# A change to a kernel

A Trainium2 kernel in raw Bass. Each change is traced through the code before it is run; then its result is given, and at the end why.

## The inputs

From the reference program:

~~~python
D_MODEL = 1024
BATCH = 1
SEQ = 512
DEPTH = 2
DEC_BATCH = 8
DEC_SEQ = 4
PAST_LEN = 4096
PAGE_SIZE = 128
N_MIXERS = 2
N_GLA = (DEPTH + 1) // 2
N_HGRN = DEPTH // 2
CHUNK = 64
GLA_HEADS = 4
GLA_KEY_DIM = D_MODEL // 2
GLA_VAL_DIM = D_MODEL
GLA_DK = GLA_KEY_DIM // GLA_HEADS
GLA_DV = GLA_VAL_DIM // GLA_HEADS
GLA_GATE_RANK = 16
GLA_GATE_NORM = 16.0
HGRN_EXPAND = 128
HGRN_HEADS = D_MODEL // HGRN_EXPAND
HGRN_F_DIM = D_MODEL
HGRN_I_DIM = D_MODEL
HGRN_DF = HGRN_F_DIM // HGRN_HEADS
HGRN_DI = HGRN_I_DIM // HGRN_HEADS
D_FF = 2816
PLE_DIM = 256
RMS_EPS = 1e-6
kernel_name = 'hybrid_gla_hgrn2_macaron_step'
_drawn_inputs = setup_inputs
def setup_inputs(seed: int = 0) -> dict:
    key = jax.random.key(seed)
    ks = iter(jax.random.split(key, 40))
    nrm = lambda shape, scale: jax.random.normal(next(ks), shape, jnp.float32) * scale
    gain = lambda shape: 1.0 + nrm(shape, 0.02)
    D = D_MODEL
    gla_in_w = 2 * GLA_KEY_DIM + 2 * GLA_VAL_DIM + GLA_GATE_RANK
    hgrn_in_w = 2 * HGRN_F_DIM + 2 * HGRN_I_DIM
    return {
        'x_prompt': nrm((BATCH, SEQ, D), 1.0),
        'x_sample': nrm((DEC_BATCH, DEC_SEQ, D), 1.0),
        'state_gla': nrm((N_GLA, DEC_BATCH, GLA_HEADS, GLA_DK, GLA_DV), 0.5),
        'state_hgrn': nrm((N_HGRN, DEC_BATCH, HGRN_HEADS, HGRN_DF, HGRN_DI), 0.5),
        'p_prompt': nrm((DEPTH, BATCH, SEQ, PLE_DIM), 1.0),
        'p_sample': nrm((DEPTH, DEC_BATCH, DEC_SEQ, PLE_DIM), 1.0),
        'ffn1_norm': gain((DEPTH, D)),
        'ffn1_w_gu': nrm((DEPTH, D, 2 * D_FF), D ** -0.5),
        'ffn1_w_down': nrm((DEPTH, D_FF, D), D_FF ** -0.5),
        'mix_norm': gain((DEPTH, D)),
        'gla_w_in': nrm((N_GLA, D, gla_in_w), D ** -0.5),
        'gla_w_gk_up': nrm((N_GLA, GLA_GATE_RANK, GLA_KEY_DIM), GLA_GATE_RANK ** -0.5),
        'gla_b_gk': nrm((N_GLA, GLA_KEY_DIM), 0.1),
        'gla_gn': gain((N_GLA, GLA_DV)),
        'gla_w_out': nrm((N_GLA, GLA_VAL_DIM, D), GLA_VAL_DIM ** -0.5),
        'hgrn_w_in': nrm((N_HGRN, D, hgrn_in_w), D ** -0.5),
        'hgrn_gn': gain((N_HGRN, HGRN_DI)),
        'hgrn_w_out': nrm((N_HGRN, HGRN_I_DIM, D), HGRN_I_DIM ** -0.5),
        'hgrn_lower_bounds': nrm((DEPTH, HGRN_F_DIM), 0.1),
        'ffn2_norm': gain((DEPTH, D)),
        'ffn2_w_gu': nrm((DEPTH, D, 2 * D_FF), D ** -0.5),
        'ffn2_w_down': nrm((DEPTH, D_FF, D), D_FF ** -0.5),
        'ple_norm': gain((DEPTH, D)),
        'ple_w_gate': nrm((DEPTH, D, D), D ** -0.5),
        'ple_w_proj': nrm((DEPTH, PLE_DIM, D), PLE_DIM ** -0.5),
        'final_norm': gain((D,)),
    }
def setup_inputs(seed=0):
    import zlib
    import numpy as np
    out = dict(_drawn_inputs(seed))
    spreads = {}
    factors = {'ffn1_norm': 3.729,
     'gla_gn': 15.034,
     'hgrn_gn': 57.296,
     'ffn2_norm': 6.566,
     'ple_norm': 64.0,
     'final_norm': 7.773}
    for name, (base, spread) in spreads.items():
        noise = np.random.default_rng([zlib.crc32(name.encode()), seed]).standard_normal(out[name].shape)
        drawn = base * np.exp(spread * noise) if base else spread * noise
        out[name] = __import__('jax').numpy.asarray(drawn.astype(out[name].dtype))
    for name, factor in factors.items():
        out[name] = (out[name] * factor).astype(out[name].dtype)
    return out
~~~

## The kernel

This version passes the check below. Parts that the changes do not touch are left out, as marked.

~~~python
from contextlib import ExitStack
import concourse.bass as bass
from concourse import mybir
ALU = mybir.AluOpType
ACT = mybir.ActivationFunctionType
F32 = mybir.dt.float32
F32R = mybir.dt.float32r
U32 = mybir.dt.uint32
P = 128
D = 1024
KT_D = D // P
T_PROMPT = 512
N_SEQ, T_SEQ = 8, 4
T_SAMPLE = N_SEQ * T_SEQ
T = T_PROMPT + T_SAMPLE
HALF = T // 2
F_FF = 2816
NF = F_FF // P
PLE = 256
EPS = 1e-6
RING = 4
UNIT = 1024
ROW_GN = 9 * KT_D
ROW_BGK = ROW_GN + 3
ROW_LB = ROW_BGK + 4
VROWS = ROW_LB + 2 * KT_D
# ... lines 27 to 33 stand in the diff
NCH = T_PROMPT // CHUNK
LEVELS = 7
REP = P // T_SAMPLE
LASTTILE = T - P
SROW = P - T_SAMPLE
# ... lines 39 to 44 left out
START = {}
# ... lines 46 to 79 left out
        self.norm = 1 if self.gla else 5
# ... lines 81 to 104 left out
def _build(nc, a, o, ctx):
    def sb(name, shape, dt=F32, where=ctx):
        return where.enter_context(nc.sbuf_tensor(name, shape, dt))
    ps = ctx.enter_context(nc.psum_tensor("ps", [P, 8, 512], F32))
    psf = ps[:].rearrange("p b n -> p (b n)")
    H = sb("h_resid", [P, KT_D, T])
    UH = sb("u_high", [P, KT_D, T], F32R)
    UL = sb("u_low", [P, KT_D, T], F32R)
    RAW = sb("w_raw", [P, RING, UNIT])
    WH = sb("w_high", [P, RING, UNIT], F32R)
    WL = sb("w_low", [P, RING, UNIT], F32R)
# ... lines 116 to 124 left out
    rstd = sb("rstd", [P, T])
    rstdT = sb("rstd_tok", [P, 5])
    ssq = sb("ssq", [P, T])
    tG = sb("t_gate", [P, T])
    tU = sb("t_up", [P, T])
    DEC = sb("decay_chunk", [P, 4, NCH])
    DECS = sb("decay_seq", [P, 4, N_SEQ])
    with ExitStack() as region:
# ... lines 133 to 138 stand in the diff
        YT = sb("y_tok", [P, 5, D], F32, region)
    with ExitStack() as region:
# ... lines 141 to 146 left out
    with ExitStack() as region:
        OHB = sb("o_high_b", [P, 4, T], F32R, region)
    with ExitStack() as region:
        Q = sb("q", [P, 4 * T], F32, region)
        K = sb("k", [P, 4 * T], F32, region)
# ... lines 152 to 180 left out
    with ExitStack() as region:
# ... lines 182 to 184 left out
    ROWS = rstd[0:VROWS, 0:P]
    gains = vecs[:, 0:ROW_GN].rearrange("p (e m) -> p e m", m=KT_D)
    def gain_row(e):
        return 2 * (e % 4) + e // 4 if e < 8 else 8
    gn = vecs[:, ROW_GN:ROW_GN + 3]
    bgk = vecs[:, ROW_BGK:ROW_BGK + 4]
    lbr = vecs[:, ROW_LB:VROWS].rearrange("p (l m) -> p l m", m=KT_D)
# ... lines 192 to 197 stand in the diff
        "diag_mm diag_out sdiag_out slvl_out chunk_exp qin_made ksuf_made ksuf_exp kdec_made dec_made "
        "kd_turned kds_turned vec_turned vec_made kd_out u_mm s_made kmask_made us_mm snew_made o_mm os_mm "
# ... lines 200 to 203 left out
    raw_sem = [s["raw0"], s["raw1"], s["raw2"], s["raw3"]]
    def pair(b):
        return ps[:, b:b + 2, 0:HALF]
    def halves(ap):
        return ap.rearrange("p (a b) -> p a b", a=2)
    def tile_of(t3, m):
        if isinstance(m, int):
            return halves(t3[:, m, :])
        return t3[:, bass.ds(m, 1), :].rearrange("p o (a b) -> p (o a) b", a=2)
    def flat_of(t3, m):
        if isinstance(m, int):
            return t3[:, m, :]
        return t3[:, bass.ds(m, 1), :].rearrange("p o t -> p (o t)")
# ... lines 217 to 252 left out
    def sample_blocks(t, gr, L):
        v = samples(t, gr).rearrange("p (n l) -> p n l", l=2 * L)
        return v[:, :, 0:L], v[:, :, L:2 * L], v[:, :, L - 1:L].to_broadcast([P, gr.NH * 16 // L, L])
    def sample_compact(t, gr, L):
        return t[:, gr.NH * 2 * P:gr.NH * (2 * P + 16)].rearrange("p (n l) -> p n l", l=L)
# ... lines 258 to 271 stand in the diff
            v = w.rearrange("(k p) n -> p k n", p=P)
            return v[:, k0:k1, bass.ds(c0, n)]
# ... lines 274 to 294 stand in the diff
        def state_loads(gr):
            st = a["state_gla"] if gr.gla else a["state_hgrn"]
            for half in range(2):
                if half == 0:
                    sp.wait_ge(s["lvl_mm"], LEVELS * (gr.gi + 1))
                else:
                    sp.wait_ge(s["kdec_made"], gr.gi + 1)
                for h in range(gr.NH):
                    sp.dma_start(S0[:, 4 * half:4 * half + 4, h * gr.V:(h + 1) * gr.V],
                                 st[0, 4 * half:4 * half + 4, gr.h0 + h].rearrange("b k v -> k b v")).then_inc(s["s0_in"], 16)
        def store_states(gr):
            out_p = o["gla_p"] if gr.gla else o["hgrn_p"]
            out_s = o["gla_s"] if gr.gla else o["hgrn_s"]
            sp.wait_ge(s["s_made"], 4 * gr.gi + 4)
            sp.dma_start(out_p[0, 0, gr.h0:gr.h0 + gr.NH].rearrange("h k v -> k h v"),
                         ST[:, 3, :].rearrange("p (h v) -> p h v", h=gr.NH)).then_inc(s["out_state"], 16)
            for half in range(2):
                sp.wait_ge(s["snew_made"], N_SEQ * gr.gi + 4 * half + 4)
# ... lines 313 to 315 left out
        def mix_sources(gr):
            w = a["gla_w_in"][0] if gr.gla else a["hgrn_w_in"][0]
            q0 = gr.h0 * P
            k0 = (512 if gr.gla else 1024) + gr.h0 * P
# ... lines 320 to 368 left out
    def _(pe):
        def weights(slot, k, kind, m0=0, mw=P, kw=P):
            w = WH if kind == "h" else WL
            return w[:, slot, k * kw + m0:k * kw + m0 + mw]
        def unit_ready(n):
            pe.wait_ge(s["lo_made"], n + 1)
        def products(slot, nk, k0, kt_total, bank, xh, xl, m0=0, kw=P, before=None, w0=0, cut=HALF):
            for k in range(nk):
                kk = k0 + k
                if before is not None:
                    before(kk)
                for part, (wk, x) in enumerate((("h", xh), ("h", xl), ("l", xh))):
                    for hf, (t0, t1) in enumerate(((0, cut), (cut, T))):
                        mm = pe.matmul(ps[:, bank + hf, 0:t1 - t0], weights(slot, w0 + k, wk, m0, P, kw),
                                       x[:, kk - w0, t0:t1],
                                       start=(kk == 0 and part == 0), stop=(kk == kt_total - 1 and part == 2))
            return mm
        def wait_u(e):
            def before(kk):
                pe.wait_ge(s["u_done"], 8 * e + kk + 1)
            return before
        def norm(e, by_token=False):
            pe.wait_ge(s["ssq_added"], 8 * e + 8)
            pe.wait_ge(s["h_done"], 8 * e + 7)
            for hf in range(2):
                mm = pe.matmul(ps[:, 4 + hf, 0:HALF], ones[:, :], ssq[:, hf * HALF:(hf + 1) * HALF], start=True, stop=True)
            if by_token:
                for c in range(5):
                    t0 = c * P if c < 4 else LASTTILE
                    mm = pe.matmul(ps[:, 4, 300 + c:301 + c], ssq[:, t0:t0 + P], ones[:, 0:1], start=True, stop=True)
# ... lines 399 to 437 stand in the diff
                down_tile(1, m4, False)
        def feature_tile(gr, j, n):
            e = gr.norm
            b = gr.feat_bank(j)
            if j < 2 and gr.g == 0:
                pe.wait_ge(s["h_done"], 8 * e + 6)
            elif gr.g == 0 and j == 2:
                pe.wait_ge(s["h_done"], 8 * e + 8)
                pe.wait_ge(s["rstd_done"], e + 1)
                pe.wait_ge(s["feat_out"], gr.feat0 + j - 1)
            elif j == gr.nfeat:
# ... lines 449 to 469 left out
            products(n % RING, KT_D, 0, KT_D, b, UH, UL,
                     before=wait_u(e) if j == 0 and gr.g == 0 else None,
# ... lines 472 to 496 left out
        def values(gr, u, n):
            unit_ready(n)
            for c in range(5):
# ... lines 500 to 506 left out
                for k in range(2):
                    kk = 2 * u + k
# ... lines 509 to 659 left out
        def out_proj(l):
# ... lines 661 to 663 left out
            def first_half(m):
                def before(kk):
# ... lines 666 to 668 left out
            def second_half(m):
                def before(kk):
# ... lines 671 to 760 left out
        def turn_out(c, m):
            cols = P if c < 4 else T_SAMPLE
# ... lines 763 to 772 left out
        for c in range(5):
            cols = P if c < 4 else T_SAMPLE
            tokens = rstd[:, c // 2 * P:c // 2 * P + P] if c % 2 else ssq[:, c * P:c * P + cols]
            mm = pe.matmul(ps[0:cols, 6, c:c + 1], tokens, ones[:, 0:1], start=True, stop=True)
        mm.then_inc(s["norm_mm"], 1)
        for c in range(3, 5):
# ... lines 779 to 782 left out
            for m in range(KT_D):
                mm = turn_out(c, m)
# ... lines 785 to 799 stand in the diff
            act.activation((tG, tU)[m % 2][:, :], H[:, m, :], ACT.Square).then_inc(s["sq_done"], 1)
        def scaled_out(m):
            act.activation(YF[:, m, :], H[:, m, :], ACT.Copy, scale=gain_of(8, m)).then_inc(s["y_even"], 1)
            act.wait_ge(s["y_even"], m + 1)
            act.activation(odd_chunks(YF[:, m, :]), odd_chunks(H[:, m, :], -1), ACT.Copy, scale=gain_of(8, m))\
               .then_inc(s["y_made"], 1)
        def high_out(e, m):
            act.activation(UH[:, m, :], H[:, m, :], ACT.Copy, scale=gain_of(e, m)).then_inc(s["uh_done"], 1)
        def tile_out(e, m, mc):
            act.wait_ge(s["h_done"], m + (8 * e + 1))
            if not isinstance(m, int) or 8 * e + m >= 2:
                act.wait_ge(s["ssq_added"], m + (8 * e - 1))
            if not isinstance(m, int):
                act.wait_ge(s["pool_const"], 1)
            if e < 8:
                act.activation(flat_of(UH, m), flat_of(H, m), ACT.Copy,
                               scale=gain_of(e, m)).then_inc(s["uh_done"], 1)
            act.activation((tG, tU)[mc % 2][:, :], flat_of(H, m), ACT.Square).then_inc(s["sq_done"], 1)
        def gain_of(e, m):
            return gains[:, gain_row(e), m:m + 1] if isinstance(m, int) else \
                gains[:, gain_row(e), bass.ds(m, 1)]
        def norm(e, by_token=False):
            act.preload_act_table_set("natural_log_exp_and_others")
            act.wait_ge(s["norm_mm"], e + 1)
            if by_token:
                act.activation(rstdT[:, :], ps[:, 4, 300:305], ACT.Ln, bias=consts[:, 0:1], scale=1.0 / D).then_inc(s["ln_done"], 1)
            act.activation(halves(rstd[:, :]), pair(4), ACT.Ln, bias=consts[:, 0:1], scale=1.0 / D).then_inc(s["ln_done"], 1)
            done = e + 1 + (e > 0) + (e > 4)
            act.wait_ge(s["ln_done"], done)
            if by_token:
                act.activation(rstdT[:, :], rstdT[:, :], ACT.Exp, scale=-0.5)
# ... lines 831 to 860 stand in the diff
                ahead(n)
                if j == 0 and gr.g == 0:
                    norm(gr.norm, True)
# ... lines 864 to 892 left out
        def values_out(gr, tiles):
            act.wait_ge(s["mm_units"], gr.v_unit + 4)
            act.wait_ge(s["rstd_done"], gr.norm + 1)
            for c in tiles:
                if c < 4:
                    ins = act.activation(V[:, c, :], ps[:, V_BANKS[c], :], ACT.Copy, scale=rstdT[:, c:c + 1])
                else:
                    for j in range(REP):
                        ins = act.activation(V[32 * j:32 * j + 32, c, :], ps[SROW:P, V_BANKS[c], :], ACT.Copy,
                                             scale=rstdT[SROW:P, c:c + 1])
# ... lines 903 to 938 left out
        def gate_end(gr):
            k = gr.gi - 1
            ex = GX[:, :]
            kk = K[:, :]
# ... lines 943 to 1019 left out
        def ple(l):
            e, n = 4 * l + 3, START["ple", l]
            for i, m in enumerate(PLE_ORDER):
# ... lines 1023 to 1038 left out
                if m == KT_D - 1 and l == 0:
                    act.wait_ge(s["mm_units"], n + len(PLE_ORDER))
# ... lines 1041 to 1053 left out
        for src in [a[nm].rearrange("l (m p) -> (l m) p", p=P) for nm in ("ffn1_norm", "mix_norm", "ffn2_norm", "ple_norm")] + \
                [a["final_norm"].rearrange("(m p) -> m p", p=P)] + \
                [a[nm].rearrange("l (m p) -> (l m) p", p=P) for nm in ("gla_gn", "hgrn_gn", "gla_b_gk", "hgrn_lower_bounds")]:
            k = src.shape[0]
            act.dma_start(ROWS[rows:rows + k, :], src).then_inc(s["const_dma"], 16)
            rows += k
        act.wait_ge(s["pool_const"], 1)
        act.wait_ge(s["vec_made"], 1)
# ... lines 1062 to 1068 stand in the diff
        act.activation(lbd[:, 2, :], lbd[:, 1, :], ACT.Exp, scale=-1.0).then_inc(s["lb_b"], 1)
        act.wait_ge(s["lb_b"], 2)
        act.activation(lbd[:, 5, :], lbd[:, 2, :], ACT.Ln, bias=consts[:, 1:2]).then_inc(s["lb_c"], 1)
        for l in range(2):
            ffn(2 * l)
# ... lines 1074 to 1077 left out
            ffn(2 * l + 1)
# ... lines 1079 to 1081 left out
        act.activation(rstdT[:, 0:4], ps[:, 6, 0:4], ACT.Ln, bias=consts[:, 0:1], scale=1.0 / D).then_inc(s["ln_done"], 1)
        act.activation(rstdT[0:T_SAMPLE, 4:5], ps[0:T_SAMPLE, 6, 4:5], ACT.Ln, bias=consts[0:T_SAMPLE, 0:1], scale=1.0 / D)\
           .then_inc(s["ln_done"], 1)
        act.wait_ge(s["ln_done"], N_LN)
        act.activation(rstdT[:, 0:4], rstdT[:, 0:4], ACT.Exp, scale=-0.5).then_inc(s["rstd_done"], 1)
        act.activation(rstdT[0:T_SAMPLE, 4:5], rstdT[0:T_SAMPLE, 4:5], ACT.Exp, scale=-0.5).then_inc(s["rstd_done"], 1)
        act.wait_ge(s["rstd_done"], 10)
        for c in (1, 3):
            act.wait_ge(s["y_turned"], c + 1)
# ... lines 1091 to 1105 stand in the diff
            dve.wait_ge(s["uh_done"], m + (8 * e + 1))
            sc = gains[:, gain_row(e), m:m + 1] if isinstance(m, int) else gains[:, gain_row(e), bass.ds(m, 1)]
            dve.scalar_tensor_tensor(out=flat_of(UL, m), in0=flat_of(H, m), scalar=sc,
                                     in1=flat_of(UH, m).bitcast(F32), op0=ALU.mult, op1=ALU.subtract)\
# ... lines 1110 to 1143 stand in the diff
            src = pair(gr.feat_bank(j))
            if scale is None:
                dve.tensor_tensor(halves(dst), src, halves(rstd[:, :]), ALU.mult).then_inc(s["feat_out"], 1)
            else:
                dve.scalar_tensor_tensor(out=halves(dst), in0=src, scalar=scale, in1=halves(rstd[:, :]),
                                         op0=ALU.mult, op1=ALU.mult).then_inc(s["feat_out"], 1)
        def head_out(gr, j, n, t, h, scale):
            dve.wait_ge(s["mm_units"], n + 1)
            dve.wait_ge(s["rstd_done"], gr.norm + 1)
# ... lines 1153 to 1405 left out
                dve.tensor_tensor(tile_of(H, m), pair(OUT_BANKS[m]), tile_of(H, m), ALU.add).then_inc(s["h_done"], 1)
# ... lines 1407 to 1409 left out
        def ple(l):
# ... lines 1411 to 1415 left out
                dve.tensor_tensor(H[:, m, :], H[:, m, :], GT[:, m, :], ALU.add).then_inc(s["h_done"], 1)
            for i, m in enumerate(PLE_ORDER):
# ... lines 1418 to 1424 left out
                if m is not None:
# ... lines 1426 to 1432 left out
                    if m == 0:
                        for kt in range(2):
                            dve.wait_ge(s["p_hi"], 2 * l + kt + 1)
                            dve.tensor_tensor(PL[:, kt, :], PT[:, kt, :], PH[:, kt, :].bitcast(F32), ALU.subtract).then_inc(s["p_lo"], 1)
                    continue
                for j in range(4 * (i - 2), 4 * (i - 2) + 4):
                    if j % 4 == 3:
                        dve.wait_ge(s["mm_units"], n + i + 1)
                    else:
                        dve.wait_ge(s["ple_mm"], 6 * l + 3 * (j // 4) + j % 4 + 1)
                    dve.tensor_copy(halves(PX[:, j, :]), pair(2 * ((j + 2) % 4))).then_inc(s["p_out"], 1)
# ... lines 1444 to 1448 left out
        def x_out(m):
            dve.wait_ge(s["x_turned"], m + 1)
            dve.tensor_copy(H[:, m, :], psf[:, 1024 * (m % 4):1024 * (m % 4) + T]).then_inc(s["h_done"], 1)
# ... lines 1452 to 1454 left out
        for m in range(KT_D):
            if m + 1 < KT_D:
                x_out(m + 1)
# ... lines 1458 to 1464 stand in the diff
        dve.tensor_tensor(seqmask[:, :, 0:2], seqmask[:, :, 0:2], seqmask[:, :, 2:4], ALU.add).then_inc(s["seqmask_made"], 1)
        dve.wait_ge(s["seqmask_made"], 1)
        dve.tensor_tensor(seqmask[:, :, 0:1], seqmask[:, :, 0:1], seqmask[:, :, 1:2], ALU.add).then_inc(s["seqmask_made"], 1)
        dve.wait_ge(s["lb_a"], 1)
        dve.tensor_scalar(lbd[:, 4, :], lbd[:, 0, :], -1.0, None, ALU.mult).then_inc(s["lb_a"], 1)
        def bounds():
            dve.wait_ge(s["lb_a"], 2)
            dve.wait_ge(s["lb_c"], 1)
            dve.scalar_tensor_tensor(out=LLB, in0=lbd[:, 4, :], scalar=0.0, in1=lbd[:, 5, :], op0=ALU.min, op1=ALU.subtract)\
# ... lines 1474 to 1488 left out
        dve.tensor_copy(rstd[:, 0:2 * P].rearrange("p (a t) -> p a t", a=2), odd_chunks(ssq[:, :], -1)).then_inc(s["ssq_turned"], 1)
        dve.wait_ge(s["rstd_done"], 10)
        for c in (0, 2, 4):
            rows = P if c < 4 else T_SAMPLE
            dve.wait_ge(s["y_turned"], c + 1)
            dve.tensor_scalar(YT[0:rows, c, :], psf[0:rows, 1024 * (c % 4):1024 * (c % 4) + D], rstdT[0:rows, c:c + 1],
                              None, ALU.mult).then_inc(s["y_out_v"], 1)
    @block.gpsimd
    def _(pool):
        def square_in(e, m, mc, first):
            pool.wait_ge(s["sq_done"], m + (8 * e + 1))
            if first:
                pool.tensor_copy(ssq[:, :], (tG, tU)[mc % 2][:, :]).then_inc(s["ssq_added"], 1)
            else:
                pool.wait_ge(s["ssq_added"], m + 8 * e)
                pool.tensor_tensor(ssq[:, :], ssq[:, :], (tG, tU)[mc % 2][:, :], ALU.add).then_inc(s["ssq_added"], 1)
        def squares(e):
# ... lines 1506 to 1515 stand in the diff
            if gr.g == 0:
                pool.wait_ge(s["h_done"], 8 * gr.norm + 8)
# ... lines 1518 to 1521 left out
            if gr.g == 0:
                pool.wait_ge(s["ssq_added"], 8 * gr.norm + 8)
            else:
                pool.wait_ge(s["lvl_mm"], LEVELS * gi)
            pool.memset(tU[:, 0:P], 0.0).then_inc(s["kt_zero"], 1)
# ... lines 1527 to 1611 left out
~~~

## The check

Each version is built for the chip and then run in the instruction-level simulator with its race detector on. The run must end, and the outputs must be finite and agree with the reference within bounds. A version can fail by a data race, a semaphore race, a deadlock, NaN or inf, wrong values, a read of memory that it has not written, or a refusal by the build. The simulator fills memory that was never written with NaN and refuses most reads of bytes that still belong to an earlier tile.

## Change 1, to the kernel above

~~~diff
--- before.py
+++ after.py
@@ -27,7 +27,10 @@
 N_VEC_LOADS = 9
 N_LN = 12
 DOWN_KT = [(0, 8), (8, 16), (16, 22)]
-UP_UNITS = 2 * NF
+PLAIN = 2
+NK = NF - PLAIN
+KH = KT_D // 2
+UP_UNITS = 2 * PLAIN
 DOWN_UNITS = 3 * KT_D
 FFN_UNITS = UP_UNITS + DOWN_UNITS
 CHUNK = 128
@@ -133,6 +136,14 @@
         HH = sb("hid_high", [P, NF, T], F32R, region)
         HL = sb("hid_low", [P, NF, T], F32R, region)
     with ExitStack() as region:
+        sb("al6_free", [P, NF * T - 4 * 512 - 8 * KH * HALF], F32, region)
+        SUM = sb("w_sums", [P, 4, 512], F32, region)
+        TD = sb("u_diffs", [P, 4, 2, KH * HALF], F32R, region)
+        HID = sb("hidden", [P, NF, T], F32, region)
+    with ExitStack() as region:
+        sb("al7_free", [P, NF * T - 8 * KH * HALF], F32, region)
+        TDF = sb("u_diffs_full", [P, 4, 2, KH * HALF], F32, region)
+    with ExitStack() as region:
         XIN = sb("x_tok", [P, 5, D], F32, region)
     with ExitStack() as region:
         YF = sb("y_feat", [P, KT_D, T], F32, region)
@@ -192,6 +203,7 @@
     names = (
         "raw0 raw1 raw2 raw3 hi_made lo_made mm_units pc masks_made const_dma x_in w_gkup_in p_in s0_in out_y "
         "out_state dve_const pool_const ident_made x_turned h_done uh_done sq_done u_done ssq_added norm_mm "
+        "b11_made diff_u diff_hi diff_lo sums_made sum_hi sum_lo prod_mm part_copied prod_out down_scaled "
         "ln_done rstd_done tg_done up_evicted silu_done hid_mul hid_hi hid_done feat_out v_out lb_a lb_b lb_c "
         "lb_done gk_mm x_out x_made gate_abs gate_exp gate_ln ls_made c_made kx_made gd_made gd_abs gd_exp "
         "gd_ln k_made gate_made q_made kt_zero wup_zero k0_made diff_made ek_made eq_made kt_made qt_made lvl_mm lvl_out "
@@ -258,14 +270,32 @@
     DK, EQ = EX[:, 0:2 * T], EX[:, 2 * T:4 * T]
     def p_sample_col(kt):
         return HALF + 32 + kt * T_SAMPLE
+    T3, T2, T1, T4 = range(4)
+    S3, S1, S2, S4 = range(4)
+    P7 = ssq[:, 0:HALF]
+    def pair_slots(base, k):
+        n = (base + 2 * k) % RING
+        return (n, n + 1) if n < RING - 1 else (0, RING - 1)
+    def pair_loads(base, F, k, slot):
+        n = base + (slot - base) % RING
+        return 16 * (n // RING + 1 + (NK // 2) * F + k // 2 + 1)
+    def loads(n):
+        return 16 * (n // RING + 1 + (NK // 2) * sum(n >= START["ffn", f] + UP_UNITS for f in range(4)))
+    def half_slot(w, base, h, n=1):
+        return w[:, (base + h // 2) % RING, (h % 2) * 512:(h % 2) * 512 + n * 512]
+    def nth(F, per, k, i):
+        return per * (NK * F + k) + i
+    def prod_no(F, k, i):
+        n = 7 * k + {"P1": 0, "P6": 2, "P2": 3, "P7": 4, "P5": 5, "P4": 6, "P3": 8}[i]
+        return 7 * NK * F + min(max(n, 1), 7 * NK)
     block = ctx.enter_context(nc.Block())
     @block.sync
     def _(sp):
         def load_unit(base, i, j, src, nkt, width):
             n = base + j
             slot = n % RING
-            if not isinstance(i, int) or n + i >= RING:
-                sp.wait_ge(s["lo_made"], i + (n - RING + 1))
+            if n >= RING:
+                sp.wait_ge(s["lo_made"], n - RING + 1)
             sp.dma_start(RAW[:, slot, 0:nkt * width].rearrange("p (k n) -> p k n", k=nkt), src)\
               .then_inc(raw_sem[slot], 16)
         def cols(w, k0, k1, c0, n):
@@ -274,21 +304,21 @@
         def ffn(F):
             l, base = F // 2, START["ffn", F]
             gu, dn = w_gu[F % 2][l], w_dn[F % 2][l]
-            def up_body(i, off):
-                for j in range(4):
-                    f2, up = j // 2, j % 2
-                    load_unit(base, off, j, cols(gu, 0, KT_D, i * (2 * P) + (f2 * P + up * F_FF), P), KT_D, P)
-            if F == 0:
-                for j in range(RING):
-                    load_unit(0, 0, j, cols(gu, 0, KT_D, (j // 2) * P + (j % 2) * F_FF, P), KT_D, P)
-            else:
-                up_body(0, 0)
-            with sp.Fori(1, NF // 2) as i:
-                up_body(i, i * 4)
-            with sp.Fori(0, 2) as i:
-                for m4 in range(4):
-                    for u, (k0, k1) in enumerate(DOWN_KT):
-                        load_unit(base + UP_UNITS, i * 12, m4 * 3 + u, cols(dn, k0, k1, i * (4 * P) + m4 * P, P), k1 - k0, P)
+            for j in range(UP_UNITS):
+                load_unit(base, 0, j, cols(gu, 0, KT_D, (j // 2) * P + (j % 2) * F_FF, P), KT_D, P)
+            for k in range(NK):
+                g, u = pair_slots(base, k)
+                if k >= 2:
+                    sp.wait_ge(s["sums_made"], nth(F, 3, k - 2, 3))
+                else:
+                    sp.wait_ge(s["lo_made"], base + 2 * k + 2)
+                for slot, c0 in ((g, 0), (u, F_FF)):
+                    sp.dma_start(RAW[:, slot, :].rearrange("p (k n) -> p k n", k=KT_D), cols(gu, 0, KT_D, c0 + (k + PLAIN) * P, P))\
+                      .then_inc(raw_sem[slot], 16)
+            sp.wait_ge(s["sums_made"], nth(F, 3, NK - 1, 3))
+            for m in range(KT_D):
+                for u, (k0, k1) in enumerate(DOWN_KT):
+                    load_unit(base + UP_UNITS, 0, m * 3 + u, cols(dn, k0, k1, m * P, P), k1 - k0, P)
         def token_loads():
             sp.dma_start(XIN[:, 0:4, :], a["x_prompt"][0].rearrange("(c p) d -> p c d", p=P)).then_inc(s["x_in"], 16)
             sp.dma_start(XIN[0:T_SAMPLE, 4, :], a["x_sample"].rearrange("b t d -> (b t) d")).then_inc(s["x_in"], 16)
@@ -399,39 +429,75 @@
             mm.then_inc(s["norm_mm"], 1)
         def ffn(F):
             base, e = START["ffn", F], 2 * F
-            def chunk(f, n, slot, first):
-                bank = 4 * (slot // 2)
-                if first and bank == 0:
+            down = base + UP_UNITS
+            def chunk(f):
+                bank = 4 * f
+                if f == 0:
                     pe.wait_ge(s["h_done"], 8 * e + 6)
-                elif first:
+                else:
                     pe.wait_ge(s["h_done"], 8 * e + 8)
                     pe.wait_ge(s["rstd_done"], e + 1)
-                else:
-                    pe.wait_ge(s["up_evicted"], f + (NF * F - 1))
                 for up in range(2):
-                    unit_ready(n + up)
-                    products((base + slot + up) % RING, KT_D, 0, KT_D, bank + 2 * up, UH, UL,
-                             before=wait_u(e) if first and bank == 0 else None).then_inc(s["mm_units"], 1)
-                    if first and bank == 0 and up == 0:
+                    n = base + 2 * f + up
+                    unit_ready(n)
+                    products(n % RING, KT_D, 0, KT_D, bank + 2 * up, UH, UL,
+                             before=wait_u(e) if f == 0 else None).then_inc(s["mm_units"], 1)
+                    if f == 0 and up == 0:
                         norm(e)
-            for c in range(2):
-                chunk(c, base + 2 * c, 2 * c, True)
-            with pe.Fori(1, NF // 2) as i:
-                for c in range(2):
-                    chunk(i * 2 + c, i * 4 + (base + 2 * c), 2 * c, False)
-            base += UP_UNITS
+            def block_of(x, kh, th):
+                return lambda k: x[:, kh * KH + k, th * HALF:(th + 1) * HALF]
+            def diff(t):
+                return [lambda k, p=p: TD[:, t, p, k * HALF:(k + 1) * HALF] for p in range(2)]
+            def product(h, xh, xl, bank, start):
+                for k in range(KH):
+                    for part, (w, x) in enumerate(((WH, xh), (WH, xl), (WL, xh))):
+                        mm = pe.matmul(ps[:, bank, 0:HALF], half_slot(w, base, h)[:, k * P:(k + 1) * P], x(k),
+                                       start=start and k == 0 and part == 0, stop=k == KH - 1 and part == 2,
+                                       skip_group_check=True)
+                mm.then_inc(s["prod_mm"], 1)
+            def last_product(k):
+                pe.wait_ge(s["sum_lo"], nth(F, 5, k, 5))
+                pe.wait_ge(s["prod_out"], nth(F, 4, k, 2))
+                product(5, block_of(UH, 1, 1), block_of(UL, 1, 1), 4 * (k % 2) + 1, False)
+            chunk(0)
+            chunk(1)
+            for k in range(NK):
+                b = 4 * (k % 2)
+                if k < PLAIN:
+                    pe.wait_ge(s["tg_done"], PLAIN * F + k + 1)
+                    pe.wait_ge(s["up_evicted"], PLAIN * F + k + 1)
+                else:
+                    pe.wait_ge(s["prod_out"], nth(F, 4, k - 2, 4))
+                pe.wait_ge(s["sum_lo"], nth(F, 5, k, 1))
+                product(0, block_of(UH, 0, 0), block_of(UL, 0, 0), b, True)
+                if k:
+                    last_product(k - 1)
+                if k == 0:
+                    pe.wait_ge(s["diff_lo"], 4 * F + 4)
+                pe.wait_ge(s["sum_lo"], nth(F, 5, k, 2))
+                pe.wait_ge(s["part_copied"], nth(F, 3, k, 1))
+                product(4, *diff(T2), b + 1, False)
+                product(1, block_of(UH, 1, 0), block_of(UL, 1, 0), b, False)
+                pe.wait_ge(s["sum_lo"], nth(F, 5, k, 3))
+                product(2, *diff(T3), b + 3, True)
+                pe.wait_ge(s["part_copied"], nth(F, 3, k, 2))
+                product(3, *diff(T1), b + 1, False)
+                pe.wait_ge(s["sum_lo"], nth(F, 5, k, 4))
+                product(6, *diff(T4), b + 2, False)
             def down_tile(i, m4, first):
                 if first:
-                    pe.wait_ge(s["up_evicted"], NF * F + (NF - 1 if m4 < 2 else NF))
+                    pe.wait_ge(s["prod_out"], nth(F, 4, NK - 2 if m4 < 2 else NK - 1, 4))
                 else:
                     pe.wait_ge(s["h_done"], 8 * (e + 1) + m4 + 1)
                 for u, (k0, k1) in enumerate(DOWN_KT):
-                    n = m4 * 3 + u
-                    unit_ready(i * 12 + (base + n))
+                    n = down + 12 * i + m4 * 3 + u
+                    unit_ready(n)
                     def before(kk):
                         if first and m4 == 0:
                             pe.wait_ge(s["hid_done"], NF * F + kk + 1)
-                    products((base + n) % RING, k1 - k0, k0, NF, 2 * m4, HH, HL, before=before).then_inc(s["mm_units"], 1)
+                            if kk == 4:
+                                last_product(NK - 1)
+                    products(n % RING, k1 - k0, k0, NF, 2 * m4, HH, HL, before=before).then_inc(s["mm_units"], 1)
             for m4 in range(4):
                 down_tile(0, m4, True)
             for m4 in range(4):
@@ -785,15 +851,16 @@
             mm.then_inc(s["y_turned"], 1)
     @block.scalar
     def _(act):
-        def high(base, i, j=0):
-            n = base + j
+        def high(n):
             slot = n % RING
-            act.wait_ge(raw_sem[slot], q16(i, n))
-            if not isinstance(i, int) or n >= RING:
-                act.wait_ge(s["mm_units"], i + (n - RING + 1))
+            act.wait_ge(raw_sem[slot], loads(n))
+            F = sum(n >= START["ffn", f] + UP_UNITS for f in range(4)) - 1
+            j = n - START["ffn", max(F, 0)] - UP_UNITS
+            if F >= 0 and j < RING:
+                act.wait_ge(s["prod_mm"], prod_no(F, NK - 1, ("P2", "P5", "P3", "P4")[j]))
+            elif n >= RING:
+                act.wait_ge(s["mm_units"], n - RING + 1)
             act.activation(WH[:, slot, :], RAW[:, slot, :], ACT.Copy).then_inc(s["hi_made"], 1)
-        def q16(i, n):
-            return (i // 4) * 16 + 16 * (n // RING + 1) if isinstance(i, int) else i * 4 + 16 * (n // RING + 1)
         def square_out(e, m):
             act.wait_ge(s["h_done"], 8 * e + m + 1)
             act.wait_ge(s["ssq_added"], 8 * e + m - 1)
@@ -831,30 +898,118 @@
             act.activation(rstd[:, :], rstd[:, :], ACT.Exp, scale=-0.5).then_inc(s["rstd_done"], 1)
         def ffn(F):
             base, e = START["ffn", F], 2 * F
-            def chunk(i4, f, j, first=False):
-                high(base, i4, j + 2)
-                high(base, i4, j + 3)
-                if first:
-                    norm(e)
-                act.wait_ge(s["tg_done"], f + (NF * F + 1))
+            def wait_raw(k, i):
+                slot = pair_slots(base, k)[i]
+                act.wait_ge(raw_sem[slot], pair_loads(base, F, k, slot))
+                return slot
+            def wait_free(k, before, plain):
+                if k == 0:
+                    act.wait_ge(s["mm_units"], base + plain + 1)
+                else:
+                    act.wait_ge(s["prod_mm"], prod_no(F, k - 1, before))
+            def high_rows(k):
+                g = wait_raw(k, 0)
+                wait_free(k, "P2", 0)
+                act.activation(half_slot(WH, base, 0, 2), RAW[:, g, :], ACT.Copy).then_inc(s["sum_hi"], 1)
+            def high_sum2(k):
+                wait_free(k, "P6", 2)
+                act.wait_ge(s["sums_made"], nth(F, 3, k, 2))
+                act.activation(half_slot(WH, base, 4), SUM[:, S2, :], ACT.Copy).then_inc(s["sum_hi"], 1)
+            def high_sums(k):
+                wait_free(k, "P5", 1)
+                act.wait_ge(s["sums_made"], nth(F, 3, k, 1))
+                act.activation(half_slot(WH, base, 2, 2), SUM[:, S3:S1 + 1, :].rearrange("p i n -> p (i n)"), ACT.Copy)\
+                   .then_inc(s["sum_hi"], 1)
+            def high_corner(k):
+                u = wait_raw(k, 1)
+                wait_free(k, "P4", 3)
+                act.activation(half_slot(WH, base, 6), RAW[:, u, 512:1024], ACT.Copy).then_inc(s["sum_hi"], 1)
+            def high_sum4(k):
+                wait_free(k, "P3", 2)
+                act.wait_ge(s["sums_made"], nth(F, 3, k, 3))
+                act.activation(half_slot(WH, base, 5), SUM[:, S4, :], ACT.Copy).then_inc(s["sum_hi"], 1)
+            def part_copy(k, i):
+                b = 4 * (k % 2) + i
+                act.wait_ge(s["prod_mm"], prod_no(F, k, ("P1", "P6")[i]))
+                if k >= 2:
+                    act.wait_ge(s["prod_out"], nth(F, 4, k - 2, 4))
+                act.activation(ps[:, b + 1, 0:HALF], ps[:, b, 0:HALF], ACT.Copy).then_inc(s["part_copied"], 1)
+            def part7(k):
+                act.wait_ge(s["prod_mm"], prod_no(F, k, "P7"))
+                if k:
+                    act.wait_ge(s["prod_out"], nth(F, 4, k - 1, 3))
+                act.activation(P7, ps[:, 4 * (k % 2) + 3, 0:HALF], ACT.Copy).then_inc(s["part_copied"], 1)
+            def up_out(f):
+                if f or F:
+                    act.wait_ge(s["hid_mul"], NF * F + f)
+                act.wait_ge(s["mm_units"], base + 2 * f + 2)
+                act.wait_ge(s["pool_const"], 1)
+                act.activation(halves(tU[:, :]), pair(4 * f + 2), ACT.Copy, scale=-1.0).then_inc(s["up_evicted"], 1)
+            def silu(f):
+                if f < PLAIN:
+                    act.wait_ge(s["tg_done"], PLAIN * F + f + 1)
+                else:
+                    act.wait_ge(s["prod_out"], nth(F, 4, f - PLAIN, 4))
                 act.activation(tG[:, :], tG[:, :], ACT.Silu).then_inc(s["silu_done"], 1)
-                act.wait_ge(s["hid_mul"], f + (NF * F + 1))
-                act.wait_ge(s["pool_const"], 1)
-                act.activation(flat_of(HH, f), tU[:, :], ACT.Copy).then_inc(s["hid_hi"], 1)
-            chunk(0, 0, 0, True)
-            chunk(0, 1, 2)
-            with act.Fori(1, NF // 2) as i:
-                for c in range(2):
-                    chunk(i * 4, i * 2 + c, 2 * c)
-            base += UP_UNITS
-            with act.Fori(0, 2) as i:
-                for m4 in range(4):
-                    for u in range(3):
-                        high(base, i * 12, 3 * m4 + u + 2)
-                    tile_out(e + 1, i * 4 + m4, m4)
+            def hid_high(f):
+                act.wait_ge(s["hid_mul"], NF * F + f + 1)
+                if f >= 2:
+                    act.wait_ge(s["sum_lo"], nth(F, 5, NK - 1, 5))
+                if f >= 6:
+                    act.wait_ge(s["prod_mm"], prod_no(F, NK - 1, ("P7", "P6", "P5", "P4")[(f - 6) // 4]))
+                act.activation(HH[:, f, :], HID[:, f, :], ACT.Copy).then_inc(s["hid_hi"], 1)
+            high(base + 2)
+            high(base + 3)
+            for i in range(KH):
+                act.wait_ge(s["h_done"], 8 * e + i + 1)
+                act.activation(SUM[:, i, 0:HALF], H[:, i, 0:HALF], ACT.Copy, scale=gain_of(e, i)).then_inc(s["b11_made"], 1)
+            norm(e)
+            for i, (t, sign) in enumerate(((T1, -1.0), (T2, -1.0), (T3, 1.0), (T4, -1.0))):
+                act.wait_ge(s["diff_u"], 16 * F + 4 * i + 4)
+                act.activation(TD[:, t, 0, :], TDF[:, t, 1, :], ACT.Copy, scale=sign).then_inc(s["diff_hi"], 1)
+            high_rows(0)
+            up_out(0)
+            silu(0)
+            high_sum2(0)
+            high_sums(0)
+            for k in range(NK):
+                high_corner(k)
+                if k == 0:
+                    up_out(1)
+                    silu(1)
+                part_copy(k, 0)
+                high_sum4(k)
+                if k:
+                    silu(k + PLAIN - 1)
+                part_copy(k, 1)
+                if k + 1 < NK:
+                    high_rows(k + 1)
+                else:
+                    high(base + UP_UNITS)
+                    for f in (0, 1):
+                        hid_high(f)
+                part7(k)
+                if k + 1 < NK:
+                    high_sum2(k + 1)
+                    high_sums(k + 1)
+            for f in range(2, 6):
+                hid_high(f)
+            high(base + UP_UNITS + 1)
+            for f in range(6, 13):
+                hid_high(f)
+            silu(NF - 1)
+            for f in range(13, NF):
+                hid_high(f)
+                if f == 16:
+                    high(base + UP_UNITS + 2)
+            for m in range(KT_D):
+                for u in range(3):
+                    if 3 * m + u:
+                        high(base + UP_UNITS + 3 * m + u + 2)
+                tile_out(e + 1, m, m)
         def ahead(n):
             if n + 2 < N_UNITS:
-                high(n + 2, 0)
+                high(n + 2)
         def features(gr):
             n = gr.start
             for j in range(gr.nfeat):
@@ -1062,7 +1217,7 @@
         for m in range(KT_D):
             tile_out(0, m, m)
             if m in (1, 4):
-                high(m // 4, 0)
+                high(m // 4)
         act.wait_ge(s["lb_a"], 1)
         act.activation(lbd[:, 1, :], lbd[:, 0, :], ACT.Abs).then_inc(s["lb_b"], 1)
         act.wait_ge(s["lb_b"], 1)
@@ -1091,15 +1246,14 @@
             act.activation(YT[:, c, :], psf[:, 1024 * c:1024 * c + D], ACT.Copy, scale=rstdT[:, c:c + 1]).then_inc(s["y_out_a"], 1)
     @block.vector
     def _(dve):
-        def low(base, i, j=0):
-            n = base + j
+        def low(n):
             slot = n % RING
-            dve.wait_ge(s["hi_made"], i + (n + 1))
+            dve.wait_ge(s["hi_made"], n + 1)
             dve.tensor_tensor(WL[:, slot, :], RAW[:, slot, :], WH[:, slot, :].bitcast(F32), ALU.subtract)\
                .then_inc(s["lo_made"], 1)
         def ahead(n):
             if n + 2 < N_UNITS:
-                low(n + 2, 0)
+                low(n + 2)
         def tile_low(e, m):
             if e == 8:
                 return
@@ -1110,34 +1264,143 @@
                .then_inc(s["u_done"], 1)
         def ffn(F):
             base, e = START["ffn", F], 2 * F
-            def chunk(i4, f, j):
-                bank = 2 * j
-                if not isinstance(f, int) or NF * F + f > 0:
-                    dve.wait_ge(s["hid_done"], f + NF * F)
-                low(base, i4, j + 2)
-                low(base, i4, j + 3)
-                dve.wait_ge(s["mm_units"], i4 + (base + j + 2))
+            t1, t2 = slice(0, HALF), slice(HALF, T)
+            def gate_out(f):
+                if f or F:
+                    dve.wait_ge(s["hid_mul"], NF * F + f)
+                dve.wait_ge(s["mm_units"], base + 2 * f + 2)
                 dve.wait_ge(s["rstd_done"], e + 1)
-                dve.tensor_tensor(halves(tG[:, :]), pair(bank), halves(rstd[:, :]), ALU.mult).then_inc(s["tg_done"], 1)
-                dve.tensor_tensor(halves(tU[:, :]), pair(bank + 2), halves(rstd[:, :]), ALU.mult).then_inc(s["up_evicted"], 1)
-                dve.wait_ge(s["hid_hi"], f + (NF * F + 1))
-                dve.tensor_tensor(flat_of(HL, f), tU[:, :], flat_of(HH, f).bitcast(F32), ALU.subtract)\
-                   .then_inc(s["hid_done"], 1)
-            for c in range(2):
-                chunk(0, c, 2 * c)
-            with dve.Fori(1, NF // 2) as i:
-                for c in range(2):
-                    chunk(i * 4, i * 2 + c, 2 * c)
-            base += UP_UNITS
-            with dve.Fori(0, 2) as i:
-                for m4 in range(4):
-                    for u in range(3):
-                        low(base, i * 12, 3 * m4 + u + 2)
-                    m = i * 4 + m4
-                    dve.wait_ge(s["mm_units"], i * 12 + (base + 3 * m4 + 3))
-                    dve.scalar_tensor_tensor(out=tile_of(H, m), in0=pair(2 * m4), scalar=0.5, in1=tile_of(H, m),
-                                             op0=ALU.mult, op1=ALU.add).then_inc(s["h_done"], 1)
-                    tile_low(e + 1, m)
+                dve.tensor_tensor(halves(tG[:, :]), pair(4 * f), halves(rstd[:, :]), ALU.mult).then_inc(s["tg_done"], 1)
+            def diffs():
+                def td(t, i):
+                    return TDF[:, t, 1, i * HALF:(i + 1) * HALF]
+                for i in range(KH):
+                    dve.wait_ge(s["b11_made"], 4 * F + i + 1)
+                    dve.scalar_tensor_tensor(out=td(T1, i), in0=H[:, i, t2], scalar=gains[:, gain_row(e), i:i + 1],
+                                             in1=SUM[:, i, 0:HALF], op0=ALU.mult, op1=ALU.subtract).then_inc(s["diff_u"], 1)
+                for i in range(KH):
+                    dve.wait_ge(s["diff_u"], 16 * F + i + 1)
+                    dve.scalar_tensor_tensor(out=td(T2, i), in0=H[:, KH + i, t2], scalar=gains[:, gain_row(e), KH + i:KH + i + 1],
+                                             in1=td(T1, i), op0=ALU.mult, op1=ALU.subtract).then_inc(s["diff_u"], 1)
+                for i in range(KH):
+                    dve.wait_ge(s["diff_u"], 16 * F + 4 + i + 1)
+                    dve.tensor_tensor(td(T3, i), td(T2, i), SUM[:, i, 0:HALF], ALU.subtract).then_inc(s["diff_u"], 1)
+                for i in range(KH):
+                    dve.scalar_tensor_tensor(out=td(T4, i), in0=H[:, KH + i, t1], scalar=gains[:, gain_row(e), KH + i:KH + i + 1],
+                                             in1=td(T2, i), op0=ALU.mult, op1=ALU.subtract).then_inc(s["diff_u"], 1)
+            def diffs_low():
+                dve.wait_ge(s["diff_u"], 16 * F + 16)
+                for i, (t, sign) in enumerate(((T1, -1.0), (T2, -1.0), (T3, 1.0), (T4, -1.0))):
+                    dve.wait_ge(s["diff_hi"], 4 * F + i + 1)
+                    dve.scalar_tensor_tensor(out=TD[:, t, 1, :], in0=TDF[:, t, 1, :], scalar=sign,
+                                             in1=TD[:, t, 0, :].bitcast(F32), op0=ALU.mult, op1=ALU.subtract)\
+                       .then_inc(s["diff_lo"], 1)
+            def sums(k):
+                g, u = pair_slots(base, k)
+                for slot in (g, u):
+                    dve.wait_ge(raw_sem[slot], pair_loads(base, F, k, slot))
+                if k:
+                    dve.wait_ge(s["sum_lo"], nth(F, 5, k - 1, 3))
+                else:
+                    dve.wait_ge(s["diff_u"], 16 * F + 12)
+                corners = bass.AP(RAW[:, 0, 0:1].tensor, RAW[:, g, 0:1].offset,
+                                  [list(RAW[:, 0, 0:1].ap[0]), [(u - g) * UNIT + 512, 2], [1, 512]])
+                dve.tensor_tensor(SUM[:, S3:S1 + 1, :], corners,
+                                  RAW[:, u, 0:512].rearrange("p (o n) -> p o n", o=1).to_broadcast([P, 2, 512]), ALU.add)\
+                   .then_inc(s["sums_made"], 1)
+            def sum2(k):
+                g, u = pair_slots(base, k)
+                dve.wait_ge(s["sums_made"], nth(F, 3, k, 1))
+                if k:
+                    dve.wait_ge(s["sum_lo"], nth(F, 5, k - 1, 2))
+                dve.tensor_tensor(SUM[:, S2, :], SUM[:, S1, :], RAW[:, g, 0:512], ALU.add).then_inc(s["sums_made"], 1)
+            def sum4(k):
+                g, u = pair_slots(base, k)
+                dve.wait_ge(s["sums_made"], nth(F, 3, k, 2))
+                if k:
+                    dve.wait_ge(s["sum_lo"], nth(F, 5, k - 1, 5))
+                dve.tensor_tensor(SUM[:, S4, :], SUM[:, S2, :], RAW[:, g, 512:1024], ALU.add).then_inc(s["sums_made"], 1)
+            def low_part(k, i):
+                g, u = pair_slots(base, k)
+                h, n, src = ((0, 2, RAW[:, g, :]), (4, 1, SUM[:, S2, :]),
+                             (2, 2, SUM[:, S3:S1 + 1, :].rearrange("p i n -> p (i n)")),
+                             (6, 1, RAW[:, u, 512:1024]), (5, 1, SUM[:, S4, :]))[i]
+                dve.wait_ge(s["sum_hi"], nth(F, 5, k, i + 1))
+                dve.tensor_tensor(half_slot(WL, base, h, n), src, half_slot(WH, base, h, n).bitcast(F32), ALU.subtract)\
+                   .then_inc(s["sum_lo"], 1)
+            def out11(k):
+                dve.wait_ge(s["hid_mul"], NF * F + PLAIN + k)
+                dve.wait_ge(s["prod_mm"], prod_no(F, k, "P2"))
+                dve.tensor_tensor(tG[:, t1], ps[:, 4 * (k % 2), 0:HALF], rstd[:, t1], ALU.mult).then_inc(s["prod_out"], 1)
+            def out22(k):
+                b = 4 * (k % 2)
+                dve.wait_ge(s["prod_mm"], prod_no(F, k, "P5"))
+                dve.wait_ge(s["part_copied"], nth(F, 3, k, 3))
+                dve.tensor_tensor(tU[:, t2], ps[:, b + 1, 0:HALF], P7, ALU.add).then_inc(s["prod_out"], 1)
+            def out21(k):
+                b = 4 * (k % 2)
+                dve.wait_ge(s["prod_mm"], prod_no(F, k, "P4"))
+                dve.tensor_tensor(tU[:, t1], ps[:, b + 2, 0:HALF], P7, ALU.add).then_inc(s["prod_out"], 1)
+            def out12(k):
+                dve.wait_ge(s["prod_mm"], prod_no(F, k, "P3"))
+                dve.tensor_tensor(tG[:, t2], ps[:, 4 * (k % 2) + 1, 0:HALF], rstd[:, t2], ALU.mult).then_inc(s["prod_out"], 1)
+            def hid_low(f):
+                dve.wait_ge(s["hid_hi"], NF * F + f + 1)
+                dve.tensor_tensor(HL[:, f, :], HID[:, f, :], HH[:, f, :].bitcast(F32), ALU.subtract).then_inc(s["hid_done"], 1)
+            low(base + 2)
+            low(base + 3)
+            diffs()
+            gate_out(0)
+            diffs_low()
+            sums(0)
+            sum2(0)
+            low_part(0, 0)
+            low_part(0, 1)
+            gate_out(1)
+            for k in range(NK):
+                if k:
+                    out21(k - 1)
+                low_part(k, 2)
+                low_part(k, 3)
+                sum4(k)
+                if k:
+                    out12(k - 1)
+                low_part(k, 4)
+                if k + 1 < NK:
+                    sums(k + 1)
+                    sum2(k + 1)
+                    low_part(k + 1, 0)
+                else:
+                    low(base + UP_UNITS)
+                out11(k)
+                if k + 1 < NK:
+                    low_part(k + 1, 1)
+                else:
+                    for f in range(4):
+                        hid_low(f)
+                out22(k)
+            out21(NK - 1)
+            for f in (4, 5):
+                hid_low(f)
+            low(base + UP_UNITS + 1)
+            for f in range(6, 10):
+                hid_low(f)
+            out12(NK - 1)
+            for f in range(10, NF):
+                hid_low(f)
+                if f == 16:
+                    low(base + UP_UNITS + 2)
+            for m in range(KT_D):
+                for u in range(3):
+                    if 3 * m + u:
+                        low(base + UP_UNITS + 3 * m + u + 2)
+                dve.wait_ge(s["mm_units"], base + UP_UNITS + 3 * m + 3)
+                b = 2 * (m % 4)
+                dve.scalar_tensor_tensor(out=pair(b), in0=pair(b), scalar=-0.5, in1=halves(rstd[:, :]),
+                                         op0=ALU.mult, op1=ALU.mult).then_inc(s["down_scaled"], 1)
+                dve.wait_ge(s["down_scaled"], KT_D * F + m + 1)
+                dve.tensor_tensor(tile_of(H, m), pair(b), tile_of(H, m), ALU.add).then_inc(s["h_done"], 1)
+                tile_low(e + 1, m)
         def feature_out(gr, j, n, dst, scale=None):
             dve.wait_ge(s["mm_units"], n + 1)
             dve.wait_ge(s["rstd_done"], gr.norm + 1)
@@ -1458,7 +1721,7 @@
             dve.wait_ge(s["h_done"], m + 1)
             tile_low(0, m)
             if m in (1, 5):
-                low(m // 4, 0)
+                low(m // 4)
         dve.wait_ge(s["vec_made"], 1)
         dve.tensor_tensor(lbd[:, 0, :], lbr[:, 0, :], lbr[:, 1, :], ALU.subtract).then_inc(s["lb_a"], 1)
         dve.wait_ge(s["masks_made"], 3)
@@ -1506,10 +1769,13 @@
             for m in range(KT_D):
                 square_in(e, m, m, m == 0)
         def ffn(F):
-            with pool.Fori(0, NF) as f:
-                pool.wait_ge(s["silu_done"], f + (NF * F + 1))
-                pool.wait_ge(s["up_evicted"], f + (NF * F + 1))
-                pool.tensor_tensor(tU[:, :], tG[:, :], tU[:, :], ALU.mult).then_inc(s["hid_mul"], 1)
+            for f in range(NF):
+                if f < PLAIN:
+                    pool.wait_ge(s["up_evicted"], PLAIN * F + f + 1)
+                else:
+                    pool.wait_ge(s["prod_out"], nth(F, 4, f - PLAIN, 4))
+                pool.wait_ge(s["silu_done"], NF * F + f + 1)
+                pool.tensor_tensor(HID[:, f, :], tG[:, :], tU[:, :], ALU.mult).then_inc(s["hid_mul"], 1)
             squares(2 * F + 1)
         def mix(gr):
             gi, NH = gr.gi, gr.NH
~~~

### Trace

1. The diff hunk by hunk.
- Constants: PLAIN=2, NK=20, KH=4, UP_UNITS=4.
- Regions: SUM, TD, HID and TDF over HH/HL.
- 13 semaphores added.
- Helpers: slot pairs, load counts, half slots, product numbers. P7 is `ssq[:, 0:HALF]`.
- sync: pair loads, then down loads.
- tensor: two plain chunks, seven products per k, banks 0-3 or 4-7.
- scalar: copies to WH, PSUM-to-PSUM copies, silu, HH.
- vector: differences, sums, low parts, outputs, HL, a two-step down result.
- gpsimd: HID = tG*tU.

2. Addresses in words per partition, from HH's start. HH is 0..11968 and HL 11968..23936. The free part is 11968-2048-8704=1216, so SUM is 1216..3264, TD 3264..11968 and HID 11968..23936. TDF starts at 11968-8704=3264. So HID[f] lies exactly on HL[f] and TDF on TD, inside the old footprint. No space grows.

3. Is the algebra right? Write G1,G2 for the gate halves, U1,U2 for the up halves, and B11,B12,B21,B22 for feature half by token half. With A21=-U1 and A22=-U2:
- `corners` reads RAW[g,0:512], then steps (u-g)*1024+512 to RAW[u,512:]. Adding U1 gives G1+U1=S3 and U2+U1=-S1.
- S2 slot: -S1+G1=-S2. S4 slot: G2-S2.
- T1=B12-B11, T2=B22-T1, T3=T2-B11=B22-B12; the stored T4 is B21-T2. Signs -1,-1,+1,-1 give -T1,-T2,T3,T2-B21.
- P5 and P6 come out right from two negatives. The fourth product is U2*(T2-B21)=-A22*T4, as C21 needs.
Bank b holds P1+P2=gate t1. Bank b+1 holds P1+P6+P5, which plus P7 is C22, and after P3 is C12. Bank b+2 holds P1+P6+P4, which plus P7 is C21. The up result is negated and lacks rstd. `up_out` uses scale=-1.0 likewise, and the down stage multiplies by `scalar=-0.5` and rstd. Per-token rstd commutes with the down matmul, so the values agree.

4. `corners` could leave the tensor. pair_slots yields (0,1),(1,2),(2,3),(0,3). The last run for g=0,u=3 starts at 3584 and ends at 4096; for g=2 it also ends at 4096. Inside, with a positive step below the 16-bit limit.

5. Accumulation onto ACT-written PSUM is the classic trap: P6 uses start=False on bank b+1 just after ACT copied P1 there. The Trainium skill's PSUM page says such a matmul adds only where has_written is set. Banks 1 and 5 received chunk(0) and chunk(1) gate halves with start=True over columns 0:272, leaving those bits set; banks 2 and 6 got the same from the up products. Norm's starts in banks 4 and 5 come before chunk(1). Later start=True products hit only b (P1) and b+3 (P7). Each FFN reruns its chunks. The copies are therefore added to.

6. Product numbers. Issue order is P1(0)=1, P6=2, P2=3, P7=4, P5=5, P4=6, P1(1)=7, P3(0)=8, P6(1)=9. `prod_no`: k=0 P1 max(0,1)=1; k=1 P1 7, P4 13; P3(0)=8; k=19 P3 min(141,140)=140. All match, and 140 per FFN carries over.

7. Bank conflicts, k=0. PE waits tg_done and up_evicted before bank 0. P1 ends, then ACT reads bank 0 and writes 1; PE's P6 waits part_copied 1, and P2 into bank 0 follows P6. After P6, ACT reads 1 and writes 2 while PE uses 0 and 3; P5 (bank 1) waits part_copied 2, and P4 (bank 2) follows. out11 reads 0 after P2. part7 reads 3 after P7. out22 reads bank 1 after P5, and P3 into bank 1 waits prod_out 2. Middle k=10: P1 into bank 0 waits prod_out(8,4); out22(8) had waited part_copied(8,3), so bank 3's ACT read is over too. Every pair is ordered.

8. RAW slots. Each slot gets ten pair loads per FFN; `pair_loads` adds k//2+1 to the plain count. base=3, k=0 gives slots (0,3), units base+1 and base, covered by lo_made base+2. For k>=2 the load waits sums_made(k-2,3). On DVE, sum4 follows low_part 2 and 3, whose sum_hi waits cover ACT's reads of RAW. The first down load waits sums_made(19,3), and loads(base+4) counts ten more.

9. WH reuse. Slot base holds P1/P2 rows, base+1 S3/S1 (P7,P5), base+2 S2/S4 (P6,P3), base+3 the corner (P4). ACT waits P2, P5, P6, P3 and P4 of k-1 respectively. Down units 0..3 wait P2, P5, P3 and P4 of k=19. Each names the last reader of the slot or half slot that is written.

10. SUM. sums(k) waits sum_lo(k-1,3), sum2 waits 2, sum4 waits 5. sums(0) waits diff_u 12, past T3's read of SUM. Same-engine reads after writes wait on sums_made. In diffs, T4 reads T2 without its own wait, but the T3 loop had waited diff_u up to 8.

11. Deadlock, middle k.
- ACT: corner, copy P1, sum4, silu(k+1), copy P6, rows(k+1), part7, sum2(k+1), sums(k+1).
- DVE: out21(k-1), low 2, low 3, sum4, out12(k-1), low 4, sums(k+1), sum2(k+1), low(k+1,0), out11, low(k+1,1), out22.
high_sum4 needs P3(k-1), which needs prod_out(k-1,2), from the previous trip. silu needs out12(k-1), issued before low 4. out11 needs hid_mul k+2, Pool's f=k+1, following that silu. low(k+1,0) needs rows(k+1), which needs P6(k) and P2(k), needing sum_lo(k,2), already given. P7(k) needs sum_lo 3. No cycle.

12. Startup: chunk(1) needs units base+2 and base+3, lowered before diffs. ACT's b11 copies precede norm, and gate_out(0) waits for norm. high_sum2(0) waits mm_units base+3 with nothing of PE pending on it. It runs.

13. The tail. PE's down tile waits hid_done 1..5 before last_product(19) at kk=4. DVE does hid_low 0..3, out22(19), out21(19), hid_low 4,5, low(base+5), hid_low 6..9, out12(19). ACT supplies hid_high 0,1, part7, 2..5, high(base+5) after P5, then 6..12, all free of P3. high(base+6) waits P3 after silu(21). It proceeds.

14. HH over TD: f=0,1 end at 1088, below SUM. f=2..5 wait sum_lo(19,5). f=6..9 cover T3 (P7), 10..13 T2 (P6), 14..17 T1 (P5), 18..21 T4 (P4); the wait tuple matches. HL is written in place after ACT read HID.

15. P7 in ssq: norm's PE read precedes P7(0) on PE. part7(k) waits prod_out(k-1,3). Pool rewrites ssq only after h_done and sq_done. tG/tU as square buffers: mm_units base+2 follows norm's ssq_added wait. XIN at F=0: ACT already waited h_done 8, hence x_turned 8.

16. Down result: scaled in PSUM, down_scaled waited, then added; one PSUM tensor input per instruction, 4-byte writes. Banks 0-3 wait prod_out(18,4), 4-7 prod_out(19,4). rstd is overwritten only after the next norm_mm, which needs all squares. Legal and ordered.

17. Left unseen: mixer callers of `high`/`low`/`load_unit`, semaphore allocation, and mixer regions' readers. Rounding growth of one Winograd level over high/low splits should be modest. The riskiest access is P6's addition onto the ACT copy in bank b+1, closed by chunk's start=True writes plus `pe.wait_ge(s["part_copied"], nth(F, 3, k, 1))`. No fault was found, so a pass is forecast.

Verdict before the run: it passes the check (chance of passing: 83 in 100).

### Result

The version passed the check.

## Why change 1 passed

A near version failed with a data race:

~~~text
PsumBankConflict: PSUM bank conflict (core 0): Activation READ(ps) and the earlier PE WRITE(ps) both use PSUM bank 0, partitions 0-31, and nothing orders them: the earlier instruction is PE instruction #259 and engine Activation is only synchronized with PE instructions through #247.
Prior Instruction I-1092 :  PE Matmult out=[dt.float32@ps_set:[[4096, 128], [1, 272]]] in=[dt.float32r@u_high_set+3808:[[4352, 128], [1, 272]], dt.float32r@w_low_set+896:[[4096, 128], [1, 128]]] start_tensor_calc=False stop_tensor_calc=True tile_size=(128, 128) tile_position=(0, 0)  update:S[prod_mm]++1
[cut]
~~~

From that version to this one:

~~~diff
--- before.py
+++ after.py
@@ -287,6 +287,6 @@
         return per * (NK * F + k) + i
     def prod_no(F, k, i):
-        n = 7 * k + {"P1": 0, "P2": 2, "P6": 3, "P7": 4, "P5": 5, "P4": 6, "P3": 8}[i]
-        return 7 * NK * F + max(n, 1)
+        n = 7 * k + {"P1": 0, "P6": 2, "P2": 3, "P7": 4, "P5": 5, "P4": 6, "P3": 8}[i]
+        return 7 * NK * F + min(max(n, 1), 7 * NK)
     block = ctx.enter_context(nc.Block())
     @block.sync
@@ -473,5 +473,4 @@
                 if k:
                     last_product(k - 1)
-                product(1, block_of(UH, 1, 0), block_of(UL, 1, 0), b, False)
                 if k == 0:
                     pe.wait_ge(s["diff_lo"], 4 * F + 4)
@@ -479,4 +478,5 @@
                 pe.wait_ge(s["part_copied"], nth(F, 3, k, 1))
                 product(4, *diff(T2), b + 1, False)
+                product(1, block_of(UH, 1, 0), block_of(UL, 1, 0), b, False)
                 pe.wait_ge(s["sum_lo"], nth(F, 5, k, 3))
                 product(2, *diff(T3), b + 3, True)
@@ -982,4 +982,5 @@
                 if k:
                     silu(k + PLAIN - 1)
+                part_copy(k, 1)
                 if k + 1 < NK:
                     high_rows(k + 1)
@@ -988,5 +989,4 @@
                     for f in (0, 1):
                         hid_high(f)
-                part_copy(k, 1)
                 part7(k)
                 if k + 1 < NK:
@@ -1354,6 +1354,6 @@
             diffs_low()
             sums(0)
+            sum2(0)
             low_part(0, 0)
-            sum2(0)
             low_part(0, 1)
             gate_out(1)
@@ -1369,4 +1369,5 @@
                 if k + 1 < NK:
                     sums(k + 1)
+                    sum2(k + 1)
                     low_part(k + 1, 0)
                 else:
@@ -1374,5 +1375,4 @@
                 out11(k)
                 if k + 1 < NK:
-                    sum2(k + 1)
                     low_part(k + 1, 1)
                 else:
~~~

The riskiest place is bank `b`. ACT copies P1 out of it with `act.activation(ps[:, b + 1, 0:HALF], ps[:, b, 0:HALF], ACT.Copy)` while PE still owes P2 to the same bank. Of trip k's products `part_copy(k, 0)` waits only for P1, so something must hold P2 back. Here `pe.wait_ge(s["part_copied"], nth(F, 3, k, 1))` stands before P6, and `product(1, ...)` follows P6, so P2 starts after the copy has ended.

In the near version `product(1, ...)` stood before that wait. Its message names a PE write with `u_high_set+3808` (feature tile 7) and `w_low_set+896` (second half, fourth block): the last matmul of P2 at F=0, k=0. A product has 12 matmuls, so #247 is likely P1's last, the point up to which ACT was synchronized, and #259 is P2's last. `prod_no` was renumbered to match: P6 is now 2 and P2 is 3.

The rule, from the PSUM page and the message, is that two engines must be ordered on one bank and quadrant.

The other risk is adding onto the ACT copy. Per the PSUM page this needs set has_written bits. The `start=True` matmuls of `chunk` set them in banks 1, 2, 5 and 6, and no later start touches one of those banks while one of the seven products has still to add there.

The trace in hindsight. The forecast was right. Step 7 decided it: it ordered P2 behind P6 and the copy, exactly what the near version lacked. Step 6's product numbers recount correctly, including the cap at 140.

Step 1 is false at "13 semaphores added": the added names line holds 11.

The pass settles step 11's and step 13's deadlock questions and step 17's unseen callers of `high`, `low` and `load_unit` for the simulator, as well as the rounding growth that step 17 guessed to be modest. Step 17 is the one that set left-out lines aside. Chip behaviour was not run.

To carry over. When one engine copies a partial sum out of a PSUM bank and TensorE later adds to that same bank, check that the matmul's queue waits for the copy before that add, and that every product count matches the new issue order.
